# A change to a kernel

A Trainium2 kernel in raw Bass. Each change is traced through the code before it is run; then its result is given, and at the end why.

## The inputs

From the reference program:

~~~python
D_MODEL = 1024
BATCH = 1
SEQ = 256
DEPTH = 2
GRID_W = 64
CTX_LEN = 256
N_BRANCH = 4
BRANCH_WIDTH = 256
POOL_WIDTH = 256
POOL_GROUPS = 4
POOL_GROUP_DIM = POOL_WIDTH // POOL_GROUPS
POOL_WINDOWS = (2, 4, 8, 16)
NA_HEADS = 4
NA_HEAD_DIM = 64
NA_WIDTH = NA_HEADS * NA_HEAD_DIM
NA_ROWS = 8
NA_COLS = 16
DIFF_HEADS = 4
DIFF_HEAD_DIM = 32
DIFF_QK_WIDTH = DIFF_HEADS * 2 * DIFF_HEAD_DIM
DIFF_V_WIDTH = DIFF_HEADS * 2 * DIFF_HEAD_DIM
MLA_HEADS = 4
MLA_NOPE_DIM = 64
MLA_ROPE_DIM = 32
MLA_V_DIM = 64
MLA_Q_RANK = 256
MLA_KV_RANK = 128
FFN_HIDDEN = 2816
N_ADA = 9
ROPE_BASE = 10000.0
Q_BLOCK = 128
NORM_EPS = 1e-6
NEG_INF = -1e30
MIX_SPLITS = (POOL_WIDTH, NA_WIDTH, NA_WIDTH, NA_WIDTH, DIFF_QK_WIDTH, DIFF_QK_WIDTH, DIFF_V_WIDTH, MLA_Q_RANK, MLA_KV_RANK, MLA_ROPE_DIM, N_BRANCH * D_MODEL)
MIX_IN_WIDTH = sum(MIX_SPLITS)
kernel_name = 'hybrid_pool_na_diff_mla_dit_block'
~~~

The reference program's inputs, by name, type and shape:

~~~text
x: float32 [1, 256, 1024]
c: float32 [1, 1024]
ctx: float32 [1, 256, 1024]
c_ctx: float32 [1024]
ada_w: float32 [2, 1024, 9216]
ada_b: float32 [2, 9216]
norm_g: float32 [2, 3, 1024]
ffn_w_in: float32 [2, 2, 1024, 5632]
ffn_w_out: float32 [2, 2, 2816, 1024]
mix_w_in: float32 [2, 1024, 6304]
pool_w: float32 [2, 4, 64, 64]
pool_scale: float32 [2, 256]
na_rpb: float32 [2, 4, 15, 31]
diff_lambda: float32 [2, 4, 32]
diff_subln_g: float32 [2, 64]
mla_q_norm_g: float32 [2, 256]
mla_kv_norm_g: float32 [2, 128]
mla_w_qb: float32 [2, 256, 384]
mla_w_kvb: float32 [2, 128, 512]
branch_w_out: float32 [2, 4, 256, 1024]
mix_w_out: float32 [2, 1024, 1024]
final_norm_g: float32 [1024]
~~~

## The kernel

This version passes the check below. Parts that the changes do not touch are left out, as marked.

~~~python
from contextlib import ExitStack
import numpy as np
import concourse.bass as bass
from concourse import mybir
F32 = mybir.dt.float32
F32R = mybir.dt.float32r
ALU = mybir.AluOpType
ACT = mybir.ActivationFunctionType
AX_X = mybir.AxisListType.X
P = 128
D = 1024
KT = D // P
LAT = 256
CTX = 256
TOK = LAT + CTX
DEPTH = 2
# ... lines 17 to 19 left out
GRID_W = 64
NA_ROWS, NA_COLS = 8, 16
RPB_ROWS, RPB_COLS = 2 * NA_ROWS - 1, 2 * NA_COLS - 1
GRID_ROWS = LAT // GRID_W
RPB_USED = 2 * GRID_ROWS - 1
# ... lines 25 to 28 left out
RING = 4
AHEAD = 3
# ... lines 31 to 44 left out
GATE_COL = 2208
TOKEN_MAJOR = ("pool", "dv", "nv")
# ... lines 47 to 54 stand in the diff
        for half in range(2):
            out += [("gate", br, 4 * half + n) for n in range(4)] + [("branch", br, half)]
        return out
    def ada(first, last):
        return [("ada", n) for n in range(first, last)]
# ... lines 60 to 72 left out
def slot_bases():
    base, at = {}, 0
    for l in range(DEPTH):
        for sub in range(3):
# ... lines 77 to 89 left out
def host_constants():
# ... lines 91 to 94 left out
    cos = np.zeros((P, LAT), np.float32)
    sin = np.zeros((P, LAT), np.float32)
    perm = np.zeros((P, P), np.float32)
    for f in range(P):
        a, r = (f % ROT) // half, f % half
        ang = pos[a] * inv[r % quarter]
        cos[f], sin[f] = np.cos(ang), np.sin(ang)
        if r < quarter:
            perm[f + quarter, f] = -1.0
        else:
            perm[f - quarter, f] = 1.0
    ident = np.eye(P, dtype=np.float32)
    blocks = np.kron(np.eye(2), np.ones((64, 64))).astype(np.float32)
    ones = np.ones((P, P), np.float32)
    j = np.arange(P) % GRID_W
# ... lines 110 to 116 stand in the diff
        for i in range(LAT):
            lo, hi = max(i - w // 2, 0), min(i - w // 2 + w, LAT)
            out[lo:hi, g, i] += np.float32(1.0) / np.float32(hi - lo)
            out[i, g, i] -= 1.0
    return np.ascontiguousarray(out.reshape(2, P, 4, LAT).transpose(1, 2, 0, 3))
# ... lines 122 to 126 left out
def build(nc, stack, t):
    base, total_slots = slot_bases()
    def sb(name, shape, dt=F32):
        return stack.enter_context(nc.sbuf_tensor(name, shape, dt))
    def sem(name):
        return stack.enter_context(nc.semaphore(name))
    raw = sb("w_raw", [P, RING, KT, P])
    w_hi = sb("w_hi", [P, RING, KT, P], F32R)
    w_lo = sb("w_lo", [P, RING, KT, P], F32R)
    h = sb("h", [P, KT, TOK])
    xh = sb("xh", [P, KT, TOK], F32R)
    xl = sb("xl", [P, KT, TOK], F32R)
    work = sb("work", [P, 4, TOK])
    silu, prod = work[:, 0:2, :], work[:, 2:4, :]
    bias = work[:, :, :].rearrange("p h (b i k) -> p h b i k", b=2, i=GRID_ROWS)
# ... lines 142 to 155 stand in the diff
    arena = sb("arena", [P, UNITS, TOK])
    start_of_arena = arena_offset(nc, arena)
    def view(name, unit, n, dt=F32):
# ... lines 159 to 165 left out
    MQ, MK, U_PT, U_P, U_Y, U_MACC = 6, 10, 16, 20, 24, 30
# ... lines 167 to 170 left out
    def unit(n):
        return arena[:, n, :]
# ... lines 173 to 177 left out
    rows = arena[:, 8, :].rearrange("p (a n) -> p a n", a=4)
    lam_row = arena[0:1, 9, :]
    norm_tmp = [unit(40 + n) for n in range(4)]
    pool_mat = arena[:, 32:36, :].rearrange("p g (t n) -> p g t n", t=2)
    pooled = arena[:, 36:38, :]
# ... lines 183 to 195 stand in the diff
        return cols[:, l * P + sub * 24:l * P + sub * 24 + 24]
    def norm_g_cols(l, sub):
        return cols[:, 72 + (l * 3 + sub) * KT:72 + (l * 3 + sub + 1) * KT]
# ... lines 199 to 223 left out
    w_loaded = [sem(f"w_loaded{s}") for s in range(RING)]
    w_hi_ready, w_lo_ready = sem("w_hi_ready"), sem("w_lo_ready")
    w_used = sem("w_used")
    in_loaded, rows_loaded, tab_loaded, lam_loaded = sem("in_loaded"), sem("rows_loaded"), sem("tab_loaded"), sem("lam_loaded")
    consts_set, eps_set, ssq_reset = sem("consts_set"), sem("eps_set"), sem("ssq_reset")
# ... lines 229 to 235 stand in the diff
    silu_ready, prod_ready, hid_h_ready, hid_l_ready = sem("silu_ready"), sem("prod_ready"), sem("hid_h_ready"), sem("hid_l_ready")
    mix_loaded, pool_loaded, bias_loaded, bias_ready = sem("mix_loaded"), sem("pool_loaded"), sem("bias_loaded"), sem("bias_ready")
    rpb_stored = sem("rpb_stored")
    proj_ready = sem("proj_ready")
    pooled_t, pooled_ready, pool_y_t, y_pool_ready = sem("pooled_t"), sem("pooled_ready"), sem("pool_y_t"), sem("y_pool_ready")
    msq_ready, msum_ready, mstd_ready, mrstd_ready, mnorm_ready = [sem(n) for n in ("msq_ready", "msum_ready", "mstd_ready", "mrstd_ready", "mnorm_ready")]
    rot_ready, rope_step = sem("rot_ready"), sem("rope_step")
    mla_t, mla_ready, kr_spread, mrot_ready = [sem(n) for n in ("mla_t", "mla_ready", "kr_spread", "mrot_ready")]
    score_ready, biased, max_step, max_ready = [sem(n) for n in ("score_ready", "biased", "max_step", "max_ready")]
    exp_ready, inv_step, probs_ready = [sem(n) for n in ("exp_ready", "inv_step", "probs_ready")]
    probs_t, probs_t_copied, attn_t, attn_ready = [sem(n) for n in ("probs_t", "probs_t_copied", "attn_t", "attn_ready")]
    dsq_ready, dsum_ready, dstd_ready, dinv_ready, dnorm_ready = [sem(n) for n in ("dsq_ready", "dsum_ready", "dstd_ready", "dinv_ready", "dnorm_ready")]
    y_h_ready, y_l_ready = sem("y_h_ready"), sem("y_l_ready")
    ada0_loaded = [sem(f"ada0_loaded{n}") for n in range(ADA0_PLACES)]
    ada0_used = sem("ada0_used")
# ... lines 251 to 270 left out
    seen = 0
    for l in range(DEPTH):
# ... lines 273 to 278 stand in the diff
    def stage_events(l, k):
        items = stages[k][1]
        slot = base[l, 1, "mix"] + sum(len(it) for _, it in stages[:k])
# ... lines 282 to 327 left out
    def bank_free(eng, l, key):
        order = uses[l][key][0]
        if order >= 2:
            _, reader, count = use_at[l][order - 2]
            eng.wait_ge(reader, count)
    def steps(eng, iters, body_slots, body, peel=False):
# ... lines 334 to 336 left out
        else:
            with eng.Fori(0, iters) as i:
                body(i)
# ... lines 340 to 345 stand in the diff
        return w[:, at, :, 0:ROT].unsqueeze(2).to_broadcast([P, KT, P // ROT, ROT])
    block = stack.enter_context(nc.Block())
    @block.sync
    def _(sp):
        sp.dma_start(x_tok[:, 0:2, :], t["x"][0].rearrange("(t p) n -> p t n", p=P)).then_inc(in_loaded, 16)
        sp.dma_start(x_tok[:, 2:4, :], t["ctx"][0].rearrange("(t p) n -> p t n", p=P)).then_inc(in_loaded, 16)
        def repeat(first, last, body):
            with sp.Fori(first + 1, last + 1) as r:
# ... lines 354 to 372 stand in the diff
                ada = t["ada_w"][min(nl, DEPTH - 1)].rearrange("(k p) n -> p k n", p=P)
                ada_col = nsub * 3 * D
                if sub != 1:
                    w_in = t["ffn_w_in"][l, sub // 2].rearrange("(k p) n -> p k n", p=P)
                    w_out = t["ffn_w_out"][l, sub // 2].rearrange("(k p) n -> p k n", p=P)
                    b = base[l, sub, "in"]
                    def load_in(i, b=b, w_in=w_in):
# ... lines 380 to 387 stand in the diff
                    b = base[l, sub, "out"]
                    per = out_slots(l, sub)
                    def load_out(i, b=b, w_out=w_out, ada=ada, per=per, ada_col=ada_col):
                        for c in range(4):
# ... lines 392 to 399 stand in the diff
                    repeat(0, 2, load_out)
                else:
                    w_mix = t["mix_w_in"][l].rearrange("(k p) n -> p k n", p=P)
                    whole = lambda w: lambda c: w[:, :, c:c + P]
                    b = base[l, sub, "proj"]
                    for s, (_, _, col) in enumerate(PROJ):
                        load(b, fixed(0), 0, s, whole(w_mix), col)
                    s = base[l, sub, "mix"]
                    for _, items in stages:
                        for item in items:
                            if item[0] == "proj":
                                load(s, fixed(0), 0, 0, whole(w_mix), PROJ_NA[item[1]][2])
# ... lines 412 to 424 stand in the diff
                    def load_mo(i, b=b, w_mo=w_mo):
                        for s in range(4):
                            load(b, i, 4, s, lambda col: w_mo[:, :, bass.ds(col, P)], i(4 * P, s * P))
                    repeat(0, 2, load_mo)
        for tt in range(2):
            sp.wait_ge(fin_copied, 2 * (tt + 1))
            sp.dma_start(t["out"][0, tt * P:(tt + 1) * P, :], out_tok[:, tt, :]).then_inc(out_stored, 16)
        sp.wait_ge(out_stored, 32)
    @block.gpsimd
    def _(pool):
        def load_rows(r0, n, a, src):
            pool.dma_start(rows[r0:r0 + n, a, :], src).then_inc(rows_loaded, 16)
        ada_rows = t["ada_b"].rearrange("l (r n) -> l r n", n=P)
# ... lines 438 to 462 left out
        for l in range(DEPTH):
# ... lines 464 to 487 left out
            for br in range(1, 4):
                for c in range(KT):
# ... lines 490 to 492 left out
                    acc = unit(U_MACC + c)[:, 0:n]
# ... lines 494 to 496 left out
    def _(pe):
# ... lines 498 to 502 left out
        for k in range(KT):
            if k >= 4:
                pe.wait_ge(xt_copied, k - 3)
            for tt in range(4):
                last = pe.transpose(ps[:, k % 4, tt * P:(tt + 1) * P], x_tok[:, tt, k * P:(k + 1) * P], ident)
            last.then_inc(xt_ready, 1)
        pe.wait_ge(lam_step, 3)
        pe.matmul(ps[:, 5, 0:2], ones[0:1, :], lam_row[:, 400:402], start=True, stop=True).then_inc(lam_bc, 1)
        def three_passes(dst, hi, lo, mh, ml, first, last):
            pe.matmul(dst, lo, mh, start=first, stop=False)
            pe.matmul(dst, hi, ml, start=False, stop=False)
            return pe.matmul(dst, hi, mh, start=False, stop=last)
        def slot_products(b, i, body_slots, s, dst, mh, ml, kt=KT, first=True, last=True):
            at = (b + s) % RING
            pe.wait_ge(w_lo_ready, i * body_slots + (b + s + 1))
            for k in range(kt):
# ... lines 519 to 543 stand in the diff
        def ffn_phase(l, sub, f):
            n = tokens(l, sub)
            q = update_index(l, sub) - 1
            b = base[l, sub, "in"]
            def pair(i, p):
# ... lines 549 to 555 left out
            at = b % RING
            pe.wait_ge(w_lo_ready, b + 1)
            for k in range(KT):
                pe.wait_ge(xl_ready, q * KT + k + 1)
                mm = three_passes(ps[:, 0, 0:n], w_hi[:, at, k, :], w_lo[:, at, k, :], xh[:, k, 0:n], xl[:, k, 0:n], k == 0, k == KT - 1)
# ... lines 561 to 567 left out
            per = out_slots(l, sub)
            def out_body(i):
                for c in range(4):
                    if not (isinstance(i, int) and i == 0):
                        pe.wait_ge(h_ready, i * 4 + ((u - 1) * KT + c - 3))
                    for part, (k0, kn) in enumerate(OUT_PARTS):
                        s = per * c + part * (per // 3)
# ... lines 575 to 587 stand in the diff
        def project(l, slot, what, bank):
            n = query_tokens(l) if what in QUERY_ONLY else TOK
            if what in TOKEN_MAJOR:
                at = slot % RING
                pe.wait_ge(w_lo_ready, slot + 1)
                for tt in range(n // P):
                    dst, tokens_of = ps[:, bank, tt * P:(tt + 1) * P], slice(tt * P, (tt + 1) * P)
                    for k in range(KT):
                        mm = three_passes(dst, xh[:, k, tokens_of], xl[:, k, tokens_of],
                                          w_hi[:, at, k, :], w_lo[:, at, k, :], k == 0, k == KT - 1)
                mm.then_inc(w_used, 1)
# ... lines 599 to 607 left out
        def pool_phase(l):
# ... lines 609 to 612 left out
            for g in range(4):
                r = g % 2 * 64
                for half in range(n // LAT):
                    for tt in range(2):
                        mm = pe.matmul(ps[r:r + 64, g // 2, half * LAT:(half + 1) * LAT],
# ... lines 618 to 657 left out
        def mixing_phase(l):
# ... lines 659 to 662 left out
            def scores(n):
# ... lines 664 to 666 left out
                for j, cc in enumerate(comp_at[l, n]):
# ... lines 668 to 673 left out
                    else:
                        r, rn, qt, kt = 0, 96, MQ + hd, MK + hd
                    pe.matmul(ps[:, cc % S_BANKS, 0:TOK - k0], unit(qt)[r:r + rn, q0:q0 + P],
                              unit(kt)[r:r + rn, k0:TOK], start=True, stop=True).then_inc(score_ready, 1)
            def transposes(n):
# ... lines 679 to 683 left out
                src = unit(U_P + comp_at[l, n][0] % 4)
                for kt in range(2 if is_ctx else 4):
                    mm = pe.transpose(ps[:, PT_BANK, kt * P:(kt + 1) * P], src[:, kt * P:(kt + 1) * P], ident)
                mm.then_inc(probs_t, 1)
            def values(n):
# ... lines 689 to 696 left out
                for kt in range(kts):
                    mm = pe.matmul(ps[r:r + 64, O_BANK, 0:256],
                                   vals[:, (2 if is_ctx else 0) + kt, hd * 64:(hd + 1) * 64], pt[:, kt, :],
                                   start=(kt == 0), stop=(kt == kts - 1))
                mm.then_inc(attn_t, 1)
# ... lines 702 to 708 stand in the diff
                    pe.wait_ge(y_l_ready, 4 * l + branch_order.index(br) + 1)
                    for c in range(4):
                        key = ("branch", br, 4 * it[2] + c)
                        bank_free(pe, l, key)
                        for k in range(2):
                            mm = three_passes(ps[:, stream_bank(l, key), 0:nt], w_hi[:, at, 4 * k + c, :], w_lo[:, at, 4 * k + c, :],
                                              y_h[:, k, 0:nt], y_l[:, k, 0:nt], k == 0, k == 1)
                        mm.then_inc(branch_t if c < 3 else w_used, 1)
# ... lines 717 to 722 left out
            for k in range(len(stages)):
# ... lines 724 to 726 left out
                for e in stage_events(l, k):
# ... lines 728 to 738 left out
                    elif e[0] == "subnorm":
                        for p in range(2):
                            bank_free(pe, l, ("subnorm", p))
# ... lines 742 to 747 stand in the diff
                for s in range(4):
                    at = (b + s) % RING
# ... lines 750 to 753 left out
                    pe.wait_ge(w_lo_ready, b + 4 * i + s + 1)
                    for k in range(KT):
                        if i == 0 and s == 0:
                            pe.wait_ge(m_l_ready, l * KT + k + 1)
# ... lines 758 to 767 stand in the diff
                    proj_phase(l)
                    pool_phase(l)
# ... lines 770 to 773 left out
        for tt in range(2):
            for k in range(KT):
                pe.wait_ge(fin_ready, k + 1)
                mm = pe.transpose(ps[:, 2 * tt + k // 4, k % 4 * P:(k % 4 + 1) * P], norm_tmp_final(k)[:, tt * P:(tt + 1) * P], ident)
# ... lines 778 to 780 left out
    def _(act):
        def split(b, i, body_slots, s):
            at = (b + s + AHEAD) % RING
            act.wait_ge(w_loaded[at], i * (body_slots // RING * 16) + 16 * ((b + s + AHEAD) // RING + 1))
            if not (isinstance(i, int) and i * body_slots + b + s + AHEAD < RING):
                act.wait_ge(w_used, i * body_slots + (b + s + AHEAD - RING + 1))
            if rotary_slot(b, i, s):
                act.copy(four(w_hi, at), four_of(raw, at)).then_inc(w_hi_ready, 1)
                return
            act.copy(w_hi[:, at], raw[:, at]).then_inc(w_hi_ready, 1)
# ... lines 791 to 793 left out
        def squares(u, i, step, c, n):
# ... lines 795 to 797 left out
            act.activation(sq[:, c % 2, 0:n], h[:, bass.ds(tile, 1), 0:n].rearrange("p a n -> p (a n)"),
                           ACT.Square).then_inc(sq_ready, 1)
        act.wait_ge(cols_ready, 1)
        act.activation(sc[:, :, :].rearrange("p w k -> p (w k)"), cond_cols, ACT.Silu).then_inc(cond_ready, 1)
        act.wait_ge(cond_ready, 1)
        act.copy(s4[:, :, 0:2].rearrange("p k w -> p w k"), sc[:, :, :]).then_inc(s4_ready, 1)
        for m in range(AHEAD):
            split(-AHEAD, 0, 0, m)
        for k in range(KT):
            act.wait_ge(xt_ready, k + 1)
            act.copy(h[:, k, :], ps[:, k % 4, :]).then_inc(xt_copied, 1)
            act.wait_ge(xt_copied, k + 1)
            if k >= 2:
                act.wait_ge(ssq_ready, k - 1)
# ... lines 812 to 817 stand in the diff
            if q == 0:
                act.wait_ge(eps_set, 1)
            act.wait_ge(sums_ready, q + 1)
            root(rstd[:, 0:n], ps[:, SUM_BANK, 0:n], D).then_inc(std_ready, 1)
            if q == 3 * DEPTH:
                return
            for k in range(KT):
                act.wait_ge(xm_ready, q * KT + k + 1)
                act.copy(xh[:, k, 0:n], norm_tmp[2 + k % 2][:, 0:n]).then_inc(xh_ready, 1)
        def ffn_phase(l, sub, f):
            n = tokens(l, sub)
            b = base[l, sub, "in"]
            def body(i):
                for p in range(2):
                    split(b, i, 4, 2 * p)
                    act.wait_ge(w_used, i * 4 + (b + 2 * p + 1))
# ... lines 834 to 838 left out
                    act.copy(hid_h[:, bass.ds(i * 2 + p, 1), 0:n].rearrange("p a n -> p (a n)"), prod[:, p, 0:n]).then_inc(hid_h_ready, 1)
# ... lines 840 to 842 left out
            b = base[l, sub, "out"]
            u = update_index(l, sub)
            per = out_slots(l, sub)
            def out_body(i):
# ... lines 847 to 852 stand in the diff
            n = query_tokens(l)
            b = base[l, 1, "proj"]
            def projected(slot, what, c, bank):
                act.wait_ge(w_used, slot + 1)
                m = n if what in QUERY_ONLY else TOK
                if what in TOKEN_MAJOR:
                    dst = token_major(what)[:, 0:m // P, c * P:(c + 1) * P]
                    act.copy(dst, ps[:, bank, 0:m].rearrange("p (t n) -> p t n", n=P)).then_inc(proj_ready, 1)
                elif what == "nq":
                    act.mul(unit(feat[what, c])[:, 0:m], ps[:, bank, 0:m], 0.125).then_inc(proj_ready, 1)
# ... lines 863 to 890 left out
            def exps(m):
                br, _, _, is_ctx = us[m]
                width = CTX if is_ctx else TOK
# ... lines 894 to 911 left out
            def copy_out(m):
# ... lines 913 to 915 left out
                r, q0 = hd % 2 * 64, LAT if is_ctx else 0
                act.wait_ge(y_l_ready, 4 * l + branch_order.index(br))
# ... lines 918 to 924 stand in the diff
                    _, _, count = uses[l][it]
                    act.wait_ge(w_used, slot + 1)
                    if count > 4:
                        act.wait_ge(gated, (count - 1) // 4 * 4)
                    act.activation(tanh_buf[it[2] % 4][:, 0:n], ps[:, stream_bank(l, it), 0:n], ACT.Tanh, scale=0.5).then_inc(tanh_ready, 1)
            for k in range(len(stages)):
# ... lines 931 to 933 left out
                for e in stage_events(l, k):
# ... lines 935 to 953 left out
                    elif e[0] == "split":
# ... lines 955 to 959 left out
                        act.copy(y_h[:, :, 0:n], y[:, :, 0:n]).then_inc(y_h_ready, 1)
            for c in range(KT):
                act.wait_ge(macc_ready, 24 * l + 16 + c + 1)
                act.copy(m_h[:, c, 0:n], unit(U_MACC + c)[:, 0:n]).then_inc(m_h_ready, 1)
            b = base[l, 1, "mixout"]
            u = update_index(l, 1)
            def out_body(i):
                for c in range(4):
                    split(b, i, 4, c)
                    squares(u, i, 4, c, n)
            steps(act, 2, 4, out_body)
# ... lines 971 to 976 stand in the diff
                    mix_phase(l)
        norm(3 * DEPTH, LAT)
        for tt in range(2):
            for a in range(2):
                act.wait_ge(fin_t, 2 * tt + a + 1)
                act.copy(out_tok[:, tt, a * 512:(a + 1) * 512], ps[:, 2 * tt + a, :]).then_inc(fin_copied, 1)
    @block.vector
    def _(dve):
        def split(b, i, body_slots, s):
            at = (b + s + AHEAD) % RING
            dve.wait_ge(w_hi_ready, i * body_slots + (b + s + AHEAD + 1))
            if rotary_slot(b, i, s):
                dve.tensor_tensor(four(w_lo, at), four_of(raw, at), four(w_hi, at), ALU.subtract).then_inc(w_lo_ready, 1)
                return
            dve.tensor_tensor(w_lo[:, at], raw[:, at], w_hi[:, at], ALU.subtract).then_inc(w_lo_ready, 1)
# ... lines 992 to 994 left out
        def add_squares(u, i, step, c, n):
            dve.wait_ge(sq_ready, i * step + (u * KT + c + 1))
            dve.wait_ge(ssq_ready, i * step + (u * KT + c))
            dve.tensor_tensor(ssq[:, 0:n], ssq[:, 0:n], sq[:, c % 2, 0:n], ALU.add).then_inc(ssq_ready, 1)
# ... lines 999 to 1002 left out
        for l in range(DEPTH):
            dve.tensor_scalar(subln_g[l], subln_col(l), 1.0 - LAM_INIT[l], None, ALU.mult).then_inc(cols_ready, 1)
        dve.wait_ge(s4_ready, 1)
        dve.tensor_tensor(s4[:, :, 2:4].rearrange("p k w -> p w k"), sc[:, :, :],
                          s4[:, :, 0:2].rearrange("p k w -> p w k"), ALU.subtract).then_inc(s4_ready, 1)
        for m in range(AHEAD):
            split(-AHEAD, 0, 0, m)
        dve.wait_ge(lam_loaded, 16)
        dl = lam_row[:, 0:256].rearrange("o (a b d) -> o a b d", a=4, b=2)
        dve.tensor_tensor(lam_row[:, 256:384].rearrange("o (a d) -> o a d", a=4), dl[:, :, 0, :], dl[:, :, 1, :], ALU.mult).then_inc(lam_step, 1)
        dve.wait_ge(lam_step, 1)
        dve.reduce_sum(lam_row[:, 384:388], lam_row[:, 256:384].rearrange("o (a d) -> o a d", a=4), AX_X).then_inc(lam_step, 1)
        for k in range(KT):
# ... lines 1016 to 1018 left out
            else:
                dve.wait_ge(ssq_ready, k)
                dve.tensor_tensor(ssq[:, :], ssq[:, :], sq[:, k % 2, :], ALU.add).then_inc(ssq_ready, 1)
        dve.wait_ge(lam_exp, 1)
        e = lam_row[:, 392:396].rearrange("o (l a) -> o l a", l=2)
        dve.tensor_tensor(lam_row[:, 400:402], e[:, :, 1], e[:, :, 0], ALU.subtract).then_inc(lam_step, 1)
# ... lines 1025 to 1047 stand in the diff
            dve.wait_ge(mods_ready, q + 1)
            dve.wait_ge(std_ready, q + 1)
            dve.reciprocal(rstd[:, 0:n], rstd[:, 0:n]).then_inc(rstd_ready, 1)
            def modulate(k):
                dve.wait_ge(xn_ready, q * KT + k + 1)
                if k >= 2:
                    dve.wait_ge(xl_ready, q * KT + k - 1)
                for w, cols_of in halves(n):
                    last = dve.tensor_scalar(norm_tmp[2 + k % 2][:, cols_of], norm_tmp[k % 2][:, cols_of],
                                             m[:, 8 + k, w:w + 1], m[:, k, w:w + 1], ALU.mult, ALU.add)
                last.then_inc(xm_ready, 1)
# ... lines 1059 to 1064 left out
        def update(l, sub, i, c, bank, n, used):
# ... lines 1066 to 1068 left out
            dve.wait_ge(w_used, used)
            hk = h[:, bass.ds(tile, 1), :].rearrange("p a n -> p (a n)")
            for w, cols_of in halves(n):
                gate = m[:, bass.ds(tile + 16, 1), w:w + 1].rearrange("p a n -> p (a n)")
                last = dve.scalar_tensor_tensor(out=hk[:, cols_of], in0=ps[:, bank, cols_of], scalar=gate,
# ... lines 1074 to 1079 stand in the diff
            n = tokens(l, sub)
            b = base[l, sub, "in"]
            def body(i):
                for p in range(2):
                    split(b, i, 4, 2 * p)
                    split(b, i, 4, 2 * p + 1)
                    dve.wait_ge(w_used, i * 4 + (b + 2 * p + 2))
# ... lines 1087 to 1089 left out
                    dve.tensor_tensor(prod[:, p, 0:n], silu[:, p, 0:n], ps[:, 2 * p + 1, 0:n], ALU.mult).then_inc(prod_ready, 1)
# ... lines 1091 to 1099 left out
            per = out_slots(l, sub)
            def out_body(i):
                for c in range(4):
                    for part in range(per):
                        maybe_split(b, i, 4 * per, per * c + part)
                    update(l, sub, i, c, 4 + c, n, i * (4 * per) + (b + per * (c + 1)))
                    add_squares(update_index(l, sub), i, 4, c, n)
# ... lines 1107 to 1113 stand in the diff
            dve.tensor_tensor(a, partner, sin[rows_of, :], ALU.mult).then_inc(rope_step, 1)
            dve.tensor_tensor(c, dst, cos[rows_of, :], ALU.mult).then_inc(rope_step, 1)
# ... lines 1116 to 1118 left out
            return dve.tensor_tensor(dst, a, c, ALU.add).then_inc(rope_step, 1)
        def mix_phase(l):
# ... lines 1121 to 1133 left out
            for hd in range(4):
                last = dve.tensor_copy(unit(MK + hd)[64:96, :], unit(feat["kr", 0])[64:96, :])
# ... lines 1136 to 1209 left out
            for k in range(len(stages)):
# ... lines 1211 to 1214 left out
                for e in stage_events(l, k):
# ... lines 1216 to 1221 left out
                    elif e[0] == "subnorm":
                        for p in range(2):
# ... lines 1224 to 1227 left out
                            dve.scalar_tensor_tensor(out=yd, in0=yd, scalar=subln_g[l], in1=sq[:, p, 0:n], op0=ALU.mult, op1=ALU.mult).then_inc(dnorm_ready, 1)
                    elif e[0] == "split":
                        dve.wait_ge(y_h_ready, 4 * l + k + 1)
                        dve.tensor_tensor(y_l[:, :, 0:n], y[:, :, 0:n], y_h[:, :, 0:n], ALU.subtract).then_inc(y_l_ready, 1)
# ... lines 1232 to 1238 stand in the diff
                for c in range(4):
                    split(b, i, 4, c)
                    update(l, 1, i, c, 4 + c, n, i * 4 + (b + c + 1))
                    add_squares(update_index(l, 1), i, 4, c, n)
            steps(dve, 2, 4, out_body)
        def inv_count(l, m):
            total = 0
            for ll in range(l + 1):
                for mm, u in enumerate(units[ll]):
                    if (ll, mm) > (l, m):
# ... lines 1249 to 1258 stand in the diff
                    mix_phase(l)
        q = 3 * DEPTH
        dve.wait_ge(std_ready, q + 1)
        dve.reciprocal(rstd[:, 0:LAT], rstd[:, 0:LAT]).then_inc(rstd_ready, 1)
        dve.wait_ge(rstd_ready, q + 1)
        for k in range(KT):
            dve.scalar_tensor_tensor(out=norm_tmp_final(k), in0=h[:, k, 0:LAT], scalar=final_g[:, k:k + 1],
                                     in1=rstd[:, 0:LAT], op0=ALU.mult, op1=ALU.mult).then_inc(fin_ready, 1)
# ... lines 1267 to 1284 left out
~~~

## The check

Each version is built for the chip and then run in the instruction-level simulator with its race detector on. The run must end, and the outputs must be finite and agree with the reference within bounds. A version can fail by a data race, a semaphore race, a deadlock, NaN or inf, wrong values, a read of memory that it has not written, or a refusal by the build. The simulator fills memory that was never written with NaN and refuses most reads of bytes that still belong to an earlier tile.

## Change 1, to the kernel above

~~~diff
--- before.py
+++ after.py
@@ -47,8 +47,12 @@
 QUERY_ONLY = ("pool", "qa", "dq", "nq")
 POOL_BR, NA_BR, DIFF_BR, MLA_BR = range(4)
 OUT_PARTS = ((0, 8), (8, 8), (16, 6))
-ADA_TILES = 3 * KT
-ADA0_CHUNK, ADA0_PLACES = 3, 5
+ADA_GROUP = 256
+ADA_GROUPS = 3 * D // ADA_GROUP
+ADA_SLOTS = 2 * ADA_GROUPS
+ADA_ROWS = 4
+ADA0_PLACES = 7
+ADA0_FIRST = 2 * D // ADA_GROUP
 def mixing_stages():
     def gated(br):
         out = []
@@ -110,7 +114,8 @@
     start = np.clip(j - NA_COLS // 2, 0, GRID_W - NA_COLS)[:, None]
     key = np.arange(GRID_W)[None, :]
     mask = np.where((key >= start) & (key < start + NA_COLS), 0.0, -1e30).astype(np.float32)
-    return np.concatenate([cos, sin, perm, ident, blocks, ones, mask], axis=1)
+    pair = np.tile(np.eye(2, dtype=np.float32), (P // 2, 1))
+    return np.concatenate([cos, sin, perm, ident, blocks, ones, mask, pair], axis=1)
 def pool_matrices():
     out = np.zeros((LAT, 4, LAT), np.float32)
     for g, w in enumerate(POOL_WINDOWS):
@@ -142,14 +147,14 @@
     ssq = sb("ssq", [P, TOK])
     sq = sb("sq", [P, 2, TOK])
     rstd = sb("rstd", [P, TOK])
-    tab = sb("tab", [P, 2 * LAT + 4 * P + GRID_W])
+    tab = sb("tab", [P, 2 * LAT + 4 * P + GRID_W + 2])
     cos, sin = tab[:, 0:LAT], tab[:, LAT:2 * LAT]
     perm, ident, blocks, ones = [tab[:, 2 * LAT + n * P:2 * LAT + (n + 1) * P] for n in range(4)]
-    mask = tab[:, 2 * LAT + 4 * P:]
+    mask = tab[:, 2 * LAT + 4 * P:2 * LAT + 4 * P + GRID_W]
+    pair = tab[0:ADA_ROWS, 2 * LAT + 4 * P + GRID_W:]
     cols = sb("cols", [P, 2 * P])
     s4 = sb("s4", [P, KT, 4], F32R)
     sc = sb("sc", [P, 2, KT])
-    mod_tmp = sb("mod_tmp", [P, 24, 2])
     mods = sb("mods", [P, 2, 24, 2])
     small = sb("small", [P, 96])
     UNITS = 2 * HT
@@ -183,13 +188,16 @@
     y = arena[:, U_Y:U_Y + 2, :]
     tanh_buf = [unit(38 + n) for n in range(4)]
     mtmp = [unit(42), unit(43)]
-    ada0 = arena[:, 10:40, :].rearrange("p (c a) n -> p c (a n)", c=ADA0_PLACES).rearrange("p c (k n) -> p c k n", k=KT)
+    ada0 = arena[:, 10:38, :].rearrange("p (c a) n -> p c (a n)", c=ADA0_PLACES).rearrange("p c (k n) -> p c k n", k=KT)
+    ada0_rows = [unit(38)[0:2, 0:ADA_GROUP], unit(39)[0:2, 0:ADA_GROUP]]
+    ada_rows = rstd[0:ADA_ROWS, 0:ADA_GROUP]
     w_qb = silu.rearrange("p a n -> p (a n)")[:, 0:768].rearrange("p (k n) -> p k n", k=2)
     w_kvb = prod[:, 0, :]
     w_pool = prod[:, 1, 0:256].rearrange("p (g n) -> p g n", g=2)
     rpb_rows = nc.dram_tensor("rpb_rows", [DEPTH, 4, RPB_USED, GRID_W, RPB_COLS], F32).ap()
     ps = stack.enter_context(nc.psum_tensor("ps", [P, 8, TOK], F32))
     SUM_BANK, PT_BANK, O_BANK, S_BANKS = 6, 4, 5, 3
+    ADA0_BANKS = (4, 7)
     def ada_bank(sub):
         return 3 if sub == 1 else 0
     def ada_b_cols(l, sub):
@@ -229,7 +237,8 @@
     xt_ready, xt_copied = sem("xt_ready"), sem("xt_copied")
     cols_t_ready, cols_ready, cond_ready, s4_ready = sem("cols_t_ready"), sem("cols_ready"), sem("cond_ready"), sem("s4_ready")
     lam_step, lam_exp, lam_bc, lam_ready = sem("lam_step"), sem("lam_exp"), sem("lam_bc"), sem("lam_ready")
-    mod_step, mods_ready = sem("mod_step"), sem("mods_ready")
+    ada0_rows_ready, ada_rows_copied = sem("ada0_rows_ready"), sem("ada_rows_copied")
+    ada_cols_ready, mod_step, mods_ready, gates_ready = [sem(n) for n in ("ada_cols_ready", "mod_step", "mods_ready", "gates_ready")]
     h_ready, sq_ready, ssq_ready = sem("h_ready"), sem("sq_ready"), sem("ssq_ready")
     sums_ready, std_ready, rstd_ready = sem("sums_ready"), sem("std_ready"), sem("rstd_ready")
     xn_ready, xm_ready, xh_ready, xl_ready = sem("xn_ready"), sem("xm_ready"), sem("xh_ready"), sem("xl_ready")
@@ -273,6 +282,7 @@
         for n, u in enumerate(units[l]):
             na_before[l, n] = seen
             seen += u[0] == NA_BR and not u[3]
+    ada_counts = {(l, sub): ADA_GROUPS + 3 * l + sub for l in range(DEPTH) for sub in range(3)}
     stages = mixing_stages()
     stage_units = [[[n for n, u in enumerate(units[l]) if u[0] == br] for br, _ in stages] for l in range(DEPTH)]
     PROJ_ALL = PROJ_SLOTS + len(PROJ_NA)
@@ -340,6 +350,10 @@
     rotary_slots = {base[l, 1, "proj"] + [what for what, _, _ in PROJ].index("kr") for l in range(DEPTH)}
     def rotary_slot(b, i, s):
         return isinstance(i, int) and b + s + AHEAD in rotary_slots
+    def wide(w, at, kt):
+        return w[:, at].rearrange("p (k a) n -> p k (a n)", k=kt)
+    def ada_cols(bank, group, n=1):
+        return ps[:, bank, bass.ds(group * 4 + ADA_GROUP, 4 * n)]
     def four(w, at):
         return w[:, at].rearrange("p k (a n) -> p k a n", n=ROT)
     def four_of(w, at):
@@ -354,19 +368,19 @@
                 body(lambda m, c: r * m + (c - m))
         def fixed(i):
             return lambda m, c: i * m + c
-        def load(b, i, body_slots, s, src, col, kt=KT):
+        def load(b, i, body_slots, s, src, col, kt=KT, shape=None):
             at = (b + s) % RING
             freed = i(body_slots, b + s - RING + 1)
             if not isinstance(freed, int) or freed > 0:
                 sp.wait_ge(w_lo_ready, freed)
-            sp.dma_start(raw[:, at, 0:kt, :], src(col)).then_inc(w_loaded[at], 16)
-        def load_ada0():
+            dst = wide(raw, at, shape) if shape else raw[:, at, 0:kt, :]
+            sp.dma_start(dst, src(col)).then_inc(w_loaded[at], 16)
+        def load_ada0(first, last):
             ada = t["ada_w"][0].rearrange("(k p) n -> p k n", p=P)
-            width = ADA0_CHUNK * P
-            for m in range(ADA_TILES // ADA0_CHUNK):
+            for m in range(first, last):
                 if m >= ADA0_PLACES:
                     sp.wait_ge(ada0_used, m - ADA0_PLACES + 1)
-                sp.dma_start(ada0[:, m % ADA0_PLACES], ada[:, :, m * width:(m + 1) * width]).then_inc(ada0_loaded[m % ADA0_PLACES], 16)
+                sp.dma_start(ada0[:, m % ADA0_PLACES], ada[:, :, m * ADA_GROUP:(m + 1) * ADA_GROUP]).then_inc(ada0_loaded[m % ADA0_PLACES], 16)
         for l in range(DEPTH):
             for sub in range(3):
                 nl, nsub = (l, sub + 1) if sub < 2 else (l + 1, 0)
@@ -380,8 +394,9 @@
                         for s in range(4):
                             load(b, i, 4, s, lambda col: w_in[:, :, bass.ds(col, P)], i(2 * P, s // 2 * P + s % 2 * FFN))
                     if b == 0:
+                        load_ada0(0, ADA0_FIRST)
                         load_in(fixed(0))
-                        load_ada0()
+                        load_ada0(ADA0_FIRST, ADA_GROUPS)
                         repeat(1, HT // 2, load_in)
                     else:
                         repeat(0, HT // 2, load_in)
@@ -392,8 +407,9 @@
                             for part, (k0, kn) in enumerate(OUT_PARTS):
                                 s = per * c + part * (per // 3)
                                 if per == 6:
-                                    load(b, i, 24, s, lambda col: ada[:, :, bass.ds(col, P)],
-                                         i(12 * P, ada_col + (3 * c + part) * P))
+                                    group, k4 = (3 * c + part) // 2, (3 * c + part) % 2 * 4
+                                    load(b, i, 24, s, lambda col: ada[:, k4:k4 + 4, bass.ds(col, ADA_GROUP)],
+                                         i(6 * ADA_GROUP, ada_col + group * ADA_GROUP), shape=4)
                                     s += 1
                                 load(b, i, 4 * per, s, lambda col: w_out[:, k0:k0 + kn, bass.ds(col, P)],
                                      i(4 * P, c * P), kn)
@@ -412,13 +428,12 @@
                             elif item[0] == "gate":
                                 load(s, fixed(0), 0, 0, whole(w_mix), GATE_COL + item[1] * D + item[2] * P)
                             elif item[0] == "ada":
-                                load(s, fixed(0), 0, 0, whole(ada), ada_col + item[1] * P)
+                                k4 = item[1] % 2 * 4
+                                load(s, fixed(0), 0, 0, lambda col: ada[:, k4:k4 + 4, col:col + ADA_GROUP],
+                                     ada_col + item[1] // 2 * ADA_GROUP, shape=4)
                             else:
-                                at = s % RING
-                                sp.wait_ge(w_lo_ready, s - RING + 1)
-                                sp.dma_start(raw[:, at].rearrange("p (k a) n -> p k (a n)", k=2),
-                                             t["branch_w_out"][l, item[1]].rearrange("(k p) n -> p k n", p=P)[:, :, item[2] * 512:(item[2] + 1) * 512])\
-                                    .then_inc(w_loaded[at], 16)
+                                w_branch = t["branch_w_out"][l, item[1]].rearrange("(k p) n -> p k n", p=P)
+                                load(s, fixed(0), 0, 0, lambda col: w_branch[:, :, col:col + 4 * P], item[2] * 4 * P, shape=2)
                             s += 1
                     w_mo = t["mix_w_out"][l].rearrange("(k p) n -> p k n", p=P)
                     b = base[l, sub, "mixout"]
@@ -519,25 +534,39 @@
                 mm = three_passes(dst, w_hi[:, at, k, :], w_lo[:, at, k, :], mh(k), ml(k),
                                   first and k == 0, last and k == kt - 1)
             mm.then_inc(w_used, 1)
-        def ada_slot(b, i, body_slots, s, bank, tile):
+        def ada_slot(b, i, body_slots, s, bank, part):
             at = (b + s) % RING
-            dst = ps[:, bank, bass.ds(tile * 4, 4)]
             pe.wait_ge(w_lo_ready, i * body_slots + (b + s + 1))
-            for k in range(KT):
-                pe.matmul(dst, w_lo[:, at, k, :], s4[:, k, :], start=(k == 0), stop=False)
-                mm = pe.matmul(dst, w_hi[:, at, k, :], s4[:, k, :], start=False, stop=(k == KT - 1))
+            hi, lo = wide(w_hi, at, 4), wide(w_lo, at, 4)
+            for k in range(4):
+                pe.matmul(ps[0:ADA_ROWS, bank, 0:ADA_GROUP], s4[:, 4 * part + k, :], lo[:, k, :], start=(part == 0 and k == 0), stop=False)
+                mm = pe.matmul(ps[0:ADA_ROWS, bank, 0:ADA_GROUP], s4[:, 4 * part + k, :], hi[:, k, :], start=False, stop=(part == 1 and k == 3))
             mm.then_inc(w_used, 1)
-        def first_ada():
-            pe.wait_ge(cond_ready, 1)
-            for m in range(ADA_TILES // ADA0_CHUNK):
+        def ada_columns(q, i, group, bank):
+            pe.wait_ge(ada_rows_copied, i * 6 + (q * ADA_GROUPS + group + 1))
+            for n in range(2):
+                mm = pe.matmul(ps[:, bank, bass.ds(i * 24 + (ADA_GROUP + 4 * group + 2 * n), 2)],
+                               ada_rows[:, n * P:(n + 1) * P], pair, start=True, stop=True)
+            return mm
+        def first_ada(first, last):
+            def columns(m):
+                pe.wait_ge(ada_rows_copied, m + 1)
+                for n in range(2):
+                    mm = pe.matmul(ps[:, 0, ADA_GROUP + 4 * m + 2 * n:ADA_GROUP + 4 * m + 2 * n + 2],
+                                   ada0_rows[m % 2][:, n * P:(n + 1) * P], pair[0:2, :], start=True, stop=True)
+                mm.then_inc(ada_cols_ready, 1)
+            for m in range(first, last):
                 place = m % ADA0_PLACES
                 pe.wait_ge(ada0_loaded[place], 16 * (m // ADA0_PLACES + 1))
-                for n in range(ADA0_CHUNK):
-                    tile = m * ADA0_CHUNK + n
-                    for k in range(KT):
-                        mm = pe.matmul(ps[:, 0, tile * 4:tile * 4 + 2], ada0[:, place, k, n * P:(n + 1) * P],
-                                       sc[:, :, k], start=(k == 0), stop=(k == KT - 1))
+                if m >= 2:
+                    pe.wait_ge(ada_rows_copied, m - 1)
+                for k in range(KT):
+                    mm = pe.matmul(ps[0:2, ADA0_BANKS[m % 2], 0:ADA_GROUP], sc[:, :, k], ada0[:, place, k, :],
+                                   start=(k == 0), stop=(k == KT - 1))
                 mm.then_inc(ada0_used, 1)
+                if m > first:
+                    columns(m - 1)
+            columns(last - 1)
         def norm_sum(q, n):
             pe.wait_ge(ssq_ready, KT * (q + 1))
             pe.matmul(ps[:, SUM_BANK, 0:n], ones, ssq[:, 0:n], start=True, stop=True).then_inc(sums_ready, 1)
@@ -575,13 +604,20 @@
                         if per == 6:
                             if isinstance(i, int) and i == 0 and c == 0 and part == 0:
                                 pe.wait_ge(prod_ready, (f + 1) * HT - 1)
-                            ada_slot(b, i, 24, s, 0, i * 12 + (3 * c + part))
+                            j = 3 * c + part
+                            if j % 2 == 0 and j > 0:
+                                ada_columns(3 * l + sub + 1, i, j // 2 - 1, 0)
+                            ada_slot(b, i, 24, s, 0, j % 2)
                             s += 1
                         if isinstance(i, int) and i == 0 and c == 0:
                             pe.wait_ge(hid_l_ready, f * HT + k0 + kn)
                         slot_products(b, i, 4 * per, s, ps[:, 4 + c, 0:n],
                                       lambda k: hid_h[:, k0 + k, 0:n], lambda k: hid_l[:, k0 + k, 0:n],
                                       kn, part == 0, part == 2)
+                if per == 6 and c == 3:
+                    mm = ada_columns(3 * l + sub + 1, i, 5, 0)
+                    if not isinstance(i, int):
+                        mm.then_inc(ada_cols_ready, 1)
             out_body(0)
             with pe.Fori(1, 2) as i:
                 out_body(i)
@@ -702,7 +738,9 @@
             nt = query_tokens(l)
             def item(slot, it):
                 if it[0] == "ada":
-                    ada_slot(slot, 0, 0, 0, ada_bank(1), it[1])
+                    if it[1] % 2 == 0 and it[1] > 0:
+                        ada_columns(3 * l + 2, 0, it[1] // 2 - 1, ada_bank(1))
+                    ada_slot(slot, 0, 0, 0, ada_bank(1), it[1] % 2)
                 elif it[0] == "branch":
                     at, br = slot % RING, it[1]
                     pe.wait_ge(w_lo_ready, slot + 1)
@@ -742,6 +780,7 @@
                             pe.wait_ge(dsq_ready, 2 * l + p + 1)
                             pe.matmul(ps[:, stream_bank(l, ("subnorm", p)), 0:nt], blocks, sq[:, p, 0:nt],
                                       start=True, stop=True).then_inc(dsum_ready, 1)
+            ada_columns(3 * l + 2, 0, ADA_GROUPS - 1, ada_bank(1)).then_inc(ada_cols_ready, 1)
             b = base[l, 1, "mixout"]
             u = update_index(l, 1)
             for i in range(2):
@@ -758,10 +797,16 @@
                         mm = three_passes(ps[:, 4 + s, 0:nt], w_hi[:, at, k, :], w_lo[:, at, k, :],
                                           m_h[:, k, 0:nt], m_l[:, k, 0:nt], k == 0, k == KT - 1)
                     mm.then_inc(w_used, 1)
-        first_ada()
+        pe.wait_ge(cond_ready, 1)
+        pe.wait_ge(xt_copied, KT)
+        first_ada(0, ADA0_FIRST)
         for l in range(DEPTH):
             for sub in range(3):
                 norm_sum(3 * l + sub, tokens(l, sub))
+                if (l, sub) == (0, 0):
+                    pe.wait_ge(mods_ready, 1)
+                    first_ada(ADA0_FIRST, ADA_GROUPS)
+                    pe.wait_ge(gates_ready, 1)
                 if sub != 1:
                     ffn_phase(l, sub, 2 * l + sub // 2)
                 else:
@@ -812,6 +857,16 @@
             act.activation(sq[:, k % 2, :], h[:, k, :], ACT.Square).then_inc(sq_ready, 1)
         act.wait_ge(lam_step, 2)
         act.activation(lam_row[:, 392:396], lam_row[:, 384:388], ACT.Exp).then_inc(lam_exp, 1)
+        def first_ada(first, last):
+            for m in range(first, last):
+                act.wait_ge(ada0_used, m + 1)
+                if m >= 2:
+                    act.wait_ge(ada_cols_ready, m - 1)
+                act.copy(ada0_rows[m % 2], ps[0:2, ADA0_BANKS[m % 2], 0:ADA_GROUP]).then_inc(ada_rows_copied, 1)
+        first_ada(0, ADA0_FIRST)
+        def copy_ada_rows(used, bank):
+            act.wait_ge(w_used, used)
+            act.copy(ada_rows, ps[0:ADA_ROWS, bank, 0:ADA_GROUP]).then_inc(ada_rows_copied, 1)
         def root(dst, src, width):
             return act.activation(dst, src, ACT.Sqrt, bias=eps_col, scale=1.0 / width)
         def norm(q, n):
@@ -847,6 +902,8 @@
                 for c in range(4):
                     for part in range(per):
                         maybe_split(b, i, 4 * per, per * c + part)
+                        if per == 6 and part % 2 == 1 and (3 * c + part // 2) % 2 == 1:
+                            copy_ada_rows(i * 24 + (b + per * c + part), 0)
                     squares(u, i, 4, c, n)
             steps(act, 2, 12, out_body, peel=(l, sub) == (DEPTH - 1, 2))
         def mix_phase(l):
@@ -918,7 +975,9 @@
                 act.copy(y[r:r + 64, hd // 2, q0:q0 + LAT], ps[r:r + 64, O_BANK, 0:LAT]).then_inc(attn_ready, 1)
             def item(slot, it):
                 split(slot, 0, 0, 0)
-                if it[0] == "proj":
+                if it[0] == "ada" and it[1] % 2 == 1:
+                    copy_ada_rows(slot + 1, ada_bank(1))
+                elif it[0] == "proj":
                     what, c, _ = PROJ_NA[it[1]]
                     projected(slot, what, c, stream_bank(l, it))
                 elif it[0] == "gate":
@@ -971,6 +1030,8 @@
         for l in range(DEPTH):
             for sub in range(3):
                 norm(3 * l + sub, tokens(l, sub))
+                if (l, sub) == (0, 0):
+                    first_ada(ADA0_FIRST, ADA_GROUPS)
                 if sub != 1:
                     ffn_phase(l, sub, 2 * l + sub // 2)
                 else:
@@ -1025,23 +1086,20 @@
         dve.wait_ge(lam_bc, 1)
         for l in range(DEPTH):
             dve.tensor_scalar(neg_lam[l], ps[:, 5, l:l + 1], -LAM_INIT[l], None, ALU.add).then_inc(lam_ready, 1)
-        def modulation(l, sub, bank, used, parts=2):
-            k = 3 * l + sub
-            m = mods[:, k % 2]
-            acc = ps[:, bank, 0:4 * ADA_TILES].rearrange("p (n c) -> p n c", c=4)
-            used()
-            dve.tensor_copy(mod_tmp[:, :, :], acc[:, :, 0:2]).then_inc(mod_step, 1)
-            dve.wait_ge(mod_step, 3 * k + 1)
-            if parts == 2:
-                dve.tensor_tensor(mod_tmp[:, :, :], mod_tmp[:, :, :], acc[:, :, 2:4], ALU.add).then_inc(mod_step, 1)
-            else:
-                dve.tensor_copy(m, mod_tmp[:, :, :]).then_inc(mod_step, 1)
-            dve.wait_ge(mod_step, 3 * k + 2)
-            dve.tensor_tensor(m, mod_tmp[:, :, :], ada_b_cols(l, sub).unsqueeze(2).to_broadcast([P, 24, 2]), ALU.add).then_inc(mod_step, 1)
-            dve.wait_ge(mod_step, 3 * k + 3)
-            dve.scalar_tensor_tensor(out=m[:, 8:16, :], in0=m[:, 8:16, :], scalar=1.0,
-                                     in1=norm_g_cols(l, sub).unsqueeze(2).to_broadcast([P, KT, 2]), op0=ALU.add, op1=ALU.mult)
-            dve.tensor_scalar(m[:, 16:24, :], m[:, 16:24, :], 0.5, None, ALU.mult).then_inc(mods_ready, 1)
+        def modulation(l, sub, bank, count, first, last):
+            m = mods[:, (3 * l + sub) % 2]
+            acc = ps[:, bank, ADA_GROUP:ADA_GROUP + 6 * KT].rearrange("p (n c) -> p n c", c=2)
+            dve.wait_ge(ada_cols_ready, count)
+            dve.tensor_tensor(m[:, first:last, :], acc[:, first:last, :],
+                              ada_b_cols(l, sub)[:, first:last].unsqueeze(2).to_broadcast([P, last - first, 2]), ALU.add).then_inc(mod_step, 1)
+            steps_done[0] += 1
+            dve.wait_ge(mod_step, steps_done[0])
+            if first == 0:
+                dve.scalar_tensor_tensor(out=m[:, 8:16, :], in0=m[:, 8:16, :], scalar=1.0,
+                                         in1=norm_g_cols(l, sub).unsqueeze(2).to_broadcast([P, KT, 2]), op0=ALU.add, op1=ALU.mult).then_inc(mods_ready, 1)
+            if last == 3 * KT:
+                dve.tensor_scalar(m[:, 16:24, :], m[:, 16:24, :], 0.5, None, ALU.mult).then_inc(gates_ready, 1)
+        steps_done = [0]
         def norm(l, sub):
             q, n = 3 * l + sub, tokens(l, sub)
             m = mods[:, q % 2]
@@ -1074,6 +1132,7 @@
                                                 in1=hk[:, cols_of], op0=ALU.mult, op1=ALU.add)
             last.then_inc(h_ready, 1)
         def reset_squares(l, sub, n):
+            dve.wait_ge(gates_ready, 3 * l + sub + 1)
             dve.memset(ssq[:, 0:n], 0.0).then_inc(ssq_reset, 1)
             dve.wait_ge(ssq_reset, update_index(l, sub))
         def ffn_phase(l, sub, f):
@@ -1107,7 +1166,7 @@
             steps(dve, 2, 12, out_body, peel=(l, sub) == (DEPTH - 1, 2))
             if per == 6:
                 nl, nsub = (l, 1) if sub == 0 else (l + 1, 0)
-                modulation(nl, nsub, 0, lambda: dve.wait_ge(w_used, b + per * KT))
+                modulation(nl, nsub, 0, ada_counts[nl, nsub], 0, 3 * KT)
         rope = [0]
         def rotate(dst, partner, rows_of):
             a, c = sq[rows_of, 0, 0:LAT], sq[rows_of, 1, 0:LAT]
@@ -1232,7 +1291,7 @@
             for c in range(KT):
                 dve.wait_ge(m_h_ready, l * KT + c + 1)
                 dve.tensor_tensor(m_l[:, c, 0:n], unit(U_MACC + c)[:, 0:n], m_h[:, c, 0:n], ALU.subtract).then_inc(m_l_ready, 1)
-            modulation(l, 2, ada_bank(1), lambda: dve.wait_ge(w_used, base[l, 1, "mixout"]))
+            modulation(l, 2, ada_bank(1), ada_counts[l, 2], 0, 3 * KT)
             b = base[l, 1, "mixout"]
             reset_squares(l, 1, n)
             def out_body(i):
@@ -1249,10 +1308,12 @@
                         break
                     total += 4 if u[0] == DIFF_BR else 1
             return total
-        modulation(0, 0, 0, lambda: dve.wait_ge(ada0_used, ADA_TILES // ADA0_CHUNK), parts=1)
+        modulation(0, 0, 0, ADA0_FIRST, 0, 2 * KT)
         for l in range(DEPTH):
             for sub in range(3):
                 norm(l, sub)
+                if (l, sub) == (0, 0):
+                    modulation(0, 0, 0, ADA_GROUPS, 2 * KT, 3 * KT)
                 if sub != 1:
                     ffn_phase(l, sub, 2 * l + sub // 2)
                 else:
~~~

### Trace

1. The hunks, in order.
 - Constants: 24 tiles become 12 groups of 256 columns; ADA0_PLACES=7, ADA0_FIRST=2*1024//256=8.
 - `host_constants`: two `pair` columns added.
 - `tab` grows by 2 columns; `mod_tmp` (48 floats) goes.
 - Arena: `ada0` is units 10 to 37, `ada0_rows` units 38 and 39, `ada_rows` is in `rstd`; new `ADA0_BANKS` (4, 7).
 - Semaphores: `ada0_rows_ready`, `ada_rows_copied`, `ada_cols_ready`, `gates_ready`.
 - `ada_counts`; helpers `wide`, `ada_cols`.
 - SP: `load` gets `shape`; `load_ada0(first, last)`; the order of the first loads changes; ada loads become half-K by 256 columns; the branch load goes through `load`.
 - PE: `ada_slot`, `ada_columns`, `first_ada`, calls in ffn out, mixing and the prologue.
 - ACT: `first_ada`, `copy_ada_rows`, calls in out_body, item and the main loop.
 - DVE: `modulation` split into two parts, `reset_squares` waits on `gates_ready`.

2. Shapes. `ada_slot` takes stationary `s4[:, 4*part+k, :]`, [128,4], and moving `wide(...)[:, k, :]`, [128,256], into `ps[0:4, bank, 0:256]`. Both operands are F32R in SBUF, and 256 fp32 fit one 2 KiB bank. `wide` with k=4 merges two adjacent blocks of 128, so each of 4 K-tiles is 256 long; the load with `shape=4` writes the same layout. `pair` rows 0 to 3 are 10, 01, 10, 01, so the column matmul adds the hi and lo rows. Stationary [4,128] with moving [4,2] gives [128,2]. These close.

3. Accumulation in the shared bank. Does the `start=True` of `ada_columns` clear the bits of an open row group? The Trainium skill's PSUM page says that `first_mm` clears the whole bank in the quadrants written. In out_body j=3c+part; columns are issued only at even j>0, just before part 0 of the next group, and after c==3. No column matmul falls between part 0 and part 1. Mixing has the same parity through `it[1] % 2 == 0`. The data are kept; only bits are cleared. This closes.

4. Column places. Body i=0 writes groups 0 to 5 at columns 256 to 279, and i=1 writes at 280 to 303. `modulation` reads 256 to 303 as 24 tiles of 2. A group of 256 columns makes two tiles, four fp32, so order and count agree.

5. Row copies. ACT copies group g after `w_used` of its part 1. PE waits `ada_rows_copied` of g before the columns and then writes part 0 of g+1. ACT's next copy waits for `w_used` of part 1 of g+1, which PE issues after reading `ada_rows`; matmuls complete in program order per the Trainium skill's TensorE page. Neither the PSUM rows nor `rstd` is overwritten early in this chain. The count per sub is 12, so `q*12+group+1` fits q=1 after the first 12 copies. Any other uses of `rstd` inside the mixing phase would be in left-out lines.

6. SP prologue. Printed order now:
 `load_ada0(0, ADA0_FIRST)`
 `load_in(fixed(0))`
 `load_ada0(ADA0_FIRST, ADA_GROUPS)`.
 In the first call m runs 0 to 7. For m=0 to 6 the test `m >= ADA0_PLACES` is false and the DMAs go out. For m=7 it is true: `sp.wait_ge(ada0_used, 7 - 7 + 1)`, that is `ada0_used` at least 1. SP stops there until PE has used group 0. The four weight loads of slots 0 to 3, each `.then_inc(w_loaded[at], 16)`, stand behind that wait. Before the change `load_in(fixed(0))` came first. Question: can `ada0_used` reach 1 without any weight load?

7. PE's road to `ada0_used`. PE does the transposes: for k=4 it waits `pe.wait_ge(xt_copied, k - 3)`, that is 1. Then it waits `lam_step` 3, `cond_ready` 1 and `xt_copied` 8. Only then does `first_ada(0, 8)` issue m=0, whose last matmul has `.then_inc(ada0_used, 1)`. So PE needs `xt_copied`, first at k=4 and again at 8.

8. ACT's road to `xt_copied`. The printed order is: `cols_ready`, silu, `s4` copy, then
 `for m in range(AHEAD): split(-AHEAD, 0, 0, m)`
 and after it the loop with `.then_inc(xt_copied, 1)`. For m=0: at=(-3+0+3)%4=0; the wait is `act.wait_ge(w_loaded[0], 0 + 16*(0//4+1))`, 16. The `w_used` wait is skipped since 0<4. `w_loaded[0]` reaches 16 only by the load of slot 0. The only printed issuer for slot 0 is `load_in(fixed(0))` under `if b == 0`, behind the SP wait of step 6. The diff does not move this split loop.

9. The circle. SP waits `ada0_used` 1; PE must first pass `xt_copied` 1 at its fifth transpose group; ACT must first pass `w_loaded[0]` 16; SP has not issued that load. Could another queue load slot 0? `raw` is written in `load` on SP, and `w_loaded` is incremented there in the printed code. Could SP's wait be met by an earlier value? `ada0_used` starts at 0 and only PE's `first_ada` increments it. Could the x and ctx loads or GpSimd release ACT? They feed `xt_ready` and `cols_ready`, not `w_loaded`. DVE also stops, at `w_hi_ready` 1 in its own split loop. No printed line breaks the circle, and it does not depend on timing.

10. Remaining places, in brief. The second range m=8 to 11 waits `ada0_used` 2 to 5, already met had the first eight run. PE waits `mods_ready` 1 before writing bank 0 columns again, and DVE's first read precedes that increment through `mod_step`. `gates_ready` 1 orders DVE's second read of bank 0 before the FFN. `reset_squares` waits 3l+sub+1, met by the same engine's earlier `modulation`. ACT reads bank 4 or 7 while PE fills the other; `ada_rows_copied` m-1 guards reuse. `ada0_rows_ready` and `ada_cols` are made and not used. `tab` grows by 8 bytes against 192 freed by `mod_tmp`.

11. Weighing. Layout, accumulation groups and row reuse close. The reordered loads do not: eight groups are asked of seven places before the first weight slot is loaded, while the release of a place depends on ACT having split that slot. It is certain on every schedule and met in the prologue, before any of the new ada matmuls. The forecast is a run that stops with SP, PE, ACT and DVE waiting on each other.

Verdict before the run: it deadlocks (chance of passing: 3 in 100).

### Result

The version deadlocked.

~~~text
DeadlockException: Deadlock detected!
simulate(): machine quiescent with 66 timeline(s) still parked — deadlock:
  core 0 I-11566: parked on SemWait { wait: SyncWait { sync_type: semaphore, id: 100, ant_name: Some("w_loaded0"), wait_mode: sem_ge_imm, wait_value: Some(16), wait_reg: None }, receive_overhead_ns: 8 }
  core 0 I-1419: parked on SemWait { wait: SyncWait { sync_type: semaphore, id: 135, ant_name: Some("rstd_ready"), wait_mode: sem_ge_imm, wait_value: Some(1), wait_reg: None }, receive_overhead_ns: 35 }
[cut]
~~~

## Trying a fix

Step 9 found this circle. The message's `w_loaded0` at 16 is the first split's wait from step 8; the `rstd_ready` wait for 1 is downstream. The message is cut. The repair tried here issues slot 0's load before SP first waits on `ada0_used`, while seven groups still go first.

~~~diff
--- before.py
+++ after.py
@@ -395,7 +395,7 @@
                             load(b, i, 4, s, lambda col: w_in[:, :, bass.ds(col, P)], i(2 * P, s // 2 * P + s % 2 * FFN))
                     if b == 0:
-                        load_ada0(0, ADA0_FIRST)
+                        load_ada0(0, ADA0_PLACES)
                         load_in(fixed(0))
-                        load_ada0(ADA0_FIRST, ADA_GROUPS)
+                        load_ada0(ADA0_PLACES, ADA_GROUPS)
                         repeat(1, HT // 2, load_in)
                     else:
~~~

Groups 0 to 6 need no wait, so slots 0 to 3 load and ACT can reach `xt_copied`. Groups 7 to 11 then wait for `ada0_used` 1 to 5, all reached within PE's first eight groups; group 7 itself needs only count 1. The patch adds no count or space. The deadlock hid everything later: the reuse of `rstd` during mixing and the order of row copies there rest partly on left-out lines. That is the main risk. Chance of passing: 77 in 100.

The patched version deadlocked.

~~~text
DeadlockException: Deadlock detected!
simulate(): machine quiescent with 24 timeline(s) still parked — deadlock:
  core 0 I-11960: parked on SemWait { wait: SyncWait { sync_type: semaphore, id: 137, ant_name: Some("xm_ready"), wait_mode: sem_ge_imm, wait_value: Some(9), wait_reg: None }, receive_overhead_ns: 8 }
  core 0 I-11962: parked on DeviceAcquire { device: Engine { engine: Activation, component: WAIT_STAGE }, role: OTHER, parts: DeviceParts { mask: 65535, mode: 0 } }
  core 0 I-11964: parked on DeviceAcquire { device: Engine { engine: Activation, component: WAIT_STAGE }, role: OTHER, parts: DeviceParts { mask: 65535, mode: 0 } }
  core 0 I-11966: parked on DeviceAcquire { device: Engine { engine: Activation, component: WAIT_STAGE }, role: OTHER, parts: DeviceParts { mask: 65535, mode: 0 } }
[cut]
~~~

### A second try, on top of the first

The first circle is gone, and a later deadlock that it hid now shows. ACT waits for `xm_ready` 9, the first tile of `norm(0, 1)`, so `sums_ready` reached 2 and the first FFN ran. DVE must first pass `modulation(0, 1, ...)`, which waits for `ada_cols_ready` 13, since `ada_counts[0, 1]` is 12 + 1. `first_ada` gives 8 + 4 = 12. The thirteenth hangs on the change's line `if not isinstance(i, int):`. A one-pass `pe.Fori(1, 2)` likely yields the plain integer 1, so neither body increments. The message is cut and does not show DVE's wait, so this is an inference. The repair must increment once, in the second body, whatever the type of `i`. The kernel's own test on `i == 0` does that. Mixing increments unconditionally and needs no mending.

~~~diff
--- before.py
+++ after.py
@@ -617,5 +617,5 @@
                 if per == 6 and c == 3:
                     mm = ada_columns(3 * l + sub + 1, i, 5, 0)
-                    if not isinstance(i, int):
+                    if not (isinstance(i, int) and i == 0):
                         mm.then_inc(ada_cols_ready, 1)
             out_body(0)
~~~

`ada_cols_ready` then becomes 13 after the first FFN, 14 after mixing, and 15, 16 and 17 later, as `ada_counts` asks. If `i` is a register instead, the emitted code stays the same and the deadlock returns; that is the main doubt. No other count or space changes. The mixing phase has still not been reached in a run, so its use of `rstd` and its row copies remain a second risk. Chance of passing: 70 in 100.

The patched version passed the check.

The pass bears out both repairs, each with a failing run before it; the patched version was not run on a chip. It cures both circles. It gives up a little of the order sought: group 7 now loads behind slots 0 to 3. The first try named `rstd` and row copies as the main risk; the next fault was the increment under `if not isinstance(i, int):`. The old and new tests differ only where `i` is an integer other than 0, so the pass shows that `i` is such an integer in the second body.

## Why change 1 failed

The first rule is in the code: a wait on an in-order stream holds everything behind it. Before the change, `load_in(fixed(0))` stood ahead of SP's first wait for a freed place, so slots 0 to 3 were loaded regardless.

The second rule is that every awaited count needs its increment on the path that is really emitted. Before the change, `modulation` here waited on `w_used`, which each ada slot increments whatever the type of `i`. The change made it wait on a count whose one increment depends on that type. With a single pass, `i` behaves as a plain integer, and the increment is never emitted.

Both waits are in the program, so a chip would hang too; the Trainium skill's page "Debugging Trainium Hangs" names unsatisfiable semaphore waits as a cause (not run on a chip).

The trace in hindsight. Steps 6 to 9 decided the first deadlock, and they hold. Step 7 lists `lam_step` 3 but not that DVE reaches it only after its own splits, a second closing of the same circle; step 9 notes only that DVE stops.

The trace missed the second fault. It counted `ada_rows_copied` in step 5 but never set the increments of `ada_cols_ready` against `ada_counts`: 8 + 4 from `first_ada`, and one more wanted from the FFN's second body. Step 5 left any other mixing-phase use of `rstd` to left-out lines; the patched version keeps that buffer and passes.

To carry over. When a prologue's loads are reordered on one DMA-issuing queue, count the loads against the buffer places and check whether the wait for a freed place needs, directly or through other engines, a load queued behind it. Then set each new semaphore's increments against its waits, and do not take a loop index that is a Python integer to mean the peeled pass: test its value as well, as `i == 0` does here.
